# A change to a kernel

A Trainium2 kernel in raw Bass. Each change is traced through the code before it is run; then its result is given, and at the end why.

## The inputs

From the reference program:

~~~python
D_MODEL = 1024
BATCH = 1
SEQ = 512
DEPTH = 2
RMS_EPS = 1e-6
SSD_D_INNER = D_MODEL
SSD_HEAD_DIM = 64
SSD_HEADS = SSD_D_INNER // SSD_HEAD_DIM
SSD_GROUPS = 2
SSD_HEADS_PER_GROUP = SSD_HEADS // SSD_GROUPS
SSD_STATE = 128
SSD_CONV = 4
SSD_CONV_DIM = SSD_D_INNER + 2 * SSD_GROUPS * SSD_STATE
SSD_CHUNK = 128
SSD_NORM_EPS = 1e-5
RET_HEADS = 4
RET_QK_DIM = D_MODEL // 2
RET_V_DIM = D_MODEL
RET_QK_HEAD = RET_QK_DIM // RET_HEADS
RET_V_HEAD = RET_V_DIM // RET_HEADS
RET_CHUNK = 128
ROPE_BASE = 10000.0
IN_WIDTHS = (SSD_D_INNER, SSD_CONV_DIM, SSD_HEADS, RET_QK_DIM, RET_QK_DIM, RET_V_DIM, RET_V_DIM)
IN_PROJ_DIM = SSD_D_INNER + SSD_CONV_DIM + SSD_HEADS + 2 * RET_QK_DIM + 2 * RET_V_DIM
MIX_WIDTH = SSD_D_INNER + RET_V_DIM
RWKV_HEAD = 64
RWKV_HEADS = D_MODEL // RWKV_HEAD
RWKV_DECAY_LORA = 64
RWKV_A_LORA = 64
RWKV_GATE_LORA = 160
RWKV_LN_EPS = 64e-5
MOE_GROUPS = 4
MOE_EXPERTS_PER_GROUP = 4
MOE_EXPERTS = MOE_GROUPS * MOE_EXPERTS_PER_GROUP
~~~

The reference program's inputs, by name, type and shape:

~~~text
x: float32 [1, 512, 1024]
norm_mix_w: float32 [2, 1024]
norm_ffn_w: float32 [2, 1024]
norm_final_w: float32 [1024]
w_in_e: float32 [1, 1024, 5648]
ssd_conv_w: float32 [1, 4, 1536]
ssd_conv_b: float32 [1, 1536]
ssd_dt_bias: float32 [1, 16]
ssd_a_log: float32 [1, 16]
ssd_d: float32 [1, 16]
ssd_norm_w: float32 [1, 1024]
w_out_e: float32 [1, 2048, 1024]
rw_mu: float32 [1, 6, 1024]
rw_wr: float32 [1, 1024, 1024]
rw_wk: float32 [1, 1024, 1024]
rw_wv: float32 [1, 1024, 1024]
rw_wo: float32 [1, 1024, 1024]
rw_w0: float32 [1, 1024]
rw_w1: float32 [1, 1024, 64]
rw_w2: float32 [1, 64, 1024]
rw_a0: float32 [1, 1024]
rw_a1: float32 [1, 1024, 64]
rw_a2: float32 [1, 64, 1024]
rw_g1: float32 [1, 1024, 160]
rw_g2: float32 [1, 160, 1024]
rw_kk: float32 [1, 1024]
rw_ka: float32 [1, 1024]
rw_rk: float32 [1, 16, 64]
rw_lnx_w: float32 [1, 1024]
rw_lnx_b: float32 [1, 1024]
moe_wg: float32 [2, 1024, 4]
moe_bg: float32 [2, 4]
moe_we: float32 [2, 1024, 16]
moe_be: float32 [2, 16]
moe_w1: float32 [2, 16, 1024, 512]
moe_w3: float32 [2, 16, 1024, 512]
moe_w2: float32 [2, 16, 512, 1024]
~~~

## The kernel

This version passes the check below. Parts that the changes do not touch are left out, as marked.

~~~python
from contextlib import ExitStack
import concourse.bass as bass
import numpy as np
from concourse import mybir
ALU = mybir.AluOpType
ACT = mybir.ActivationFunctionType
F32 = mybir.dt.float32
I32 = mybir.dt.int32
U32 = mybir.dt.uint32
AX = mybir.AxisListType
P = 128
SEQ, D = 512, 1024
NT = SEQ // P
KD = D // P
HALF = 512
DEPTH = 2
RMS_EPS = 1e-6
S_HEADS, S_HD, S_GROUPS, S_N, S_CONV = 16, 64, 2, 128, 4
S_HPG = S_HEADS // S_GROUPS
XBC_BLOCKS = (D + 2 * S_GROUPS * S_N) // P
XPAD = SEQ + S_CONV - 1
R_HEADS, R_QK, R_V = 4, 128, 256
MOV = 4
W_HEADS, W_HD, W_LORA, G_LORA = 16, 64, 64, 160
LN_EPS = 64e-5
LOG_DECAY = -float(np.exp(-0.5))
GROUPS, EPG = 4, 4
EXPERTS, FF = GROUPS * EPG, 512
# ... lines 29 to 39 left out
TABLE = MAX_VISITS + 2
ROUTER_ROWS = 32
ROUTED = GROUPS + EXPERTS
# ... lines 43 to 48 stand in the diff
K0 = Q0 + R_HEADS * R_QK
V0 = K0 + R_HEADS * R_QK
G0 = V0 + D
# ... lines 52 to 54 left out
HK = KD // 2
# ... lines 56 to 65 left out
def shape_constants():
    i = np.arange(P)
    f = np.float32
    ident = np.eye(P)
    upto = (i[:, None] <= i[None, :])
    before = (i[:, None] < i[None, :])
    after = (i[:, None] > i[None, :])
# ... lines 73 to 83 left out
    common = np.concatenate([ident, upto, before, after, same_half, half_sel, visit, np.ones((P, P)), fold, slot_of, row_of, iota16, np.tile(head, (P, 1)), more, expert_step, row_half, -2 * visit - 1], 1).astype(f)
# ... lines 85 to 88 left out
    half = R_QK // 2
# ... lines 90 to 95 left out
C_IDENT, C_UPTO, C_BEFORE, C_AFTER, C_SAME = (P * n for n in range(5))
C_HALF = 5 * P
C_VISIT = C_HALF + 2
C_ONES = C_VISIT + TABLE
C_FOLD = C_ONES + P
C_SLOT = C_FOLD + GROUPS + EXPERTS
# ... lines 102 to 116 left out
    def __init__(self, engine, sem):
        self.engine, self.sem, self.n = engine, sem, 0
    def add(self, ins):
        ins.then_inc(self.sem, 1)
        self.n += 1
        return self.n
# ... lines 123 to 127 left out
    def wait(self, n=None):
# ... lines 129 to 132 left out
class Trunk:
    def __init__(self, nc):
        self.nc, self.phase_semaphores = nc, []
    def semaphore(self, name):
        self.phase_semaphores.append(self.nc.alloc_semaphore(name))
        return self.phase_semaphores[-1]
# ... lines 139 to 151 left out
    def load(self, sp):
        for j in range(4):
            sp.dma_start(self.room13[:, 1, 2 * j:2 * j + 2], self.w13[0, j]).then_inc(self.s_w13[j], 16)
        for j in range(2):
            sp.dma_start(self.room2[:, 1, 2 * j:2 * j + 2], self.w2[0, j]).then_inc(self.s_w2[j], 16)
class Norm:
    def __init__(self, t, tag, w_col, xn, ut, ms, banks, used=(None,) * NT, ffn=False):
        self.t, self.w_col, self.xn, self.ut, self.ms, self.banks, self.used = t, w_col, xn, ut, ms, banks, used
        self.s_ms, self.s_root, self.s_inv = (t.semaphore(f"{tag}_{n}") for n in ("ms", "root", "inverse"))
        self.s_part, self.s_copied = (t.semaphore(f"{tag}_{n}") for n in ("partial_logits", "logits_copied")) if ffn else (None, None)
        self.s_xn, self.s_tr, self.s_ev = (t.semaphore(f"{tag}_{n}") for n in ("xn", "transposed", "evacuated"))
    def mean_square(self, dve, m):
        t = self.t
        t.nc.vector.tensor_tensor_reduce(self.xn[:, m, :], t.h[:, m, :], t.h[:, m, :],
                                         1.0 / D, 0.0, ALU.mult, ALU.add, self.ms[:, m:m + 1]).then_inc(self.s_ms, 1)
    def root(self, act, m):
        act.wait_ge(self.s_ms, m + 1)
        self.t.nc.scalar.activation(self.ms[:, m:m + 1], self.ms[:, m:m + 1], ACT.Sqrt, bias=self.t.eps[:, 0:1]).then_inc(self.s_root, 1)
    def squares(self, act, m, ready, count):
        act.wait_ge(ready, count)
        self.t.nc.scalar.activation(self.xn[:, m, :], self.t.h[:, m, :], ACT.Square, accum_out=self.ms[:, m:m + 1]).then_inc(self.s_ms, 1)
    def root_of_sum(self, act, m):
        act.wait_ge(self.s_ms, m + 1)
        self.t.nc.scalar.activation(self.ms[:, m:m + 1], self.ms[:, m:m + 1], ACT.Sqrt, bias=self.t.eps[:, 0:1], scale=1.0 / D).then_inc(self.s_root, 1)
    def inverse(self, dve, m):
        dve.wait_ge(self.s_root, m + 1)
        self.t.nc.vector.reciprocal(self.ms[:, m:m + 1], self.ms[:, m:m + 1]).then_inc(self.s_inv, 1)
    def scale(self, act, m):
        act.wait_ge(self.s_inv, m + 1)
        self.t.nc.scalar.activation(self.xn[:, m, :], self.t.h[:, m, :], ACT.Copy, scale=self.ms[:, m:m + 1]).then_inc(self.s_xn, 1)
    def store(self, sp, layer):
        t = self.t
        for m in range(NT):
            sp.wait_ge(self.s_xn, m + 1)
            sp.dma_start(t.xrows[m * P:(m + 1) * P, :], self.xn[:, m, :]).then_inc(t.s_rows[layer], 16)
# ... lines 187 to 203 left out
    def scale_on_vector(self, dve, m):
        dve.wait_ge(self.s_inv, m + 1)
        self.t.nc.vector.tensor_scalar(self.xn[:, m, :], self.t.h[:, m, :], self.ms[:, m:m + 1], None, ALU.mult).then_inc(self.s_xn, 1)
# ... lines 207 to 214 left out
    def copy_parts(self, act, first, last):
        act.wait_ge(self.s_part, last)
        self.t.nc.scalar.activation(self.t.parts[:, first * P:last * P], self.t.bank[PARTS[first]][:, first * P:last * P], ACT.Copy).then_inc(self.s_copied, 1)
# ... lines 218 to 233 left out
        sem = lambda n: t.semaphore(f"combine{layer}_{n}")
        self.s_row = [sem(f"row{i}") for i in range(2 * NT)]
        self.s_mask, self.s_masked, self.s_spread, self.s_turned, self.s_kept, self.s_part, self.s_add = (
            sem(n) for n in ("mask", "masked", "spread", "turned", "kept", "last_part", "added"))
# ... lines 238 to 245 left out
        self.pos, self.n_all, self.turned, self.y, self.y2 = pos, n_all, turned, y, y2
# ... lines 247 to 250 left out
        slots = lambda blocks: wide(t.common[:, C_SLOT:C_SLOT + 32 * blocks].rearrange("p (s r) -> p s r", s=blocks).unsqueeze(1), P, NT, blocks, 32)
# ... lines 252 to 272 left out
        ch.add(nc.vector.scalar_tensor_tensor(out=self.rel[0], in0=self.gone, scalar=float(FAR), in1=self.pos[:, :, :], op0=ALU.mult, op1=ALU.add))
# ... lines 274 to 322 left out
        for half in range(2):
# ... lines 324 to 328 left out
    def __init__(self, t, c, tag, w_col, xn, ut, layer, rows, w_next):
        self.t, self.w_next = t, w_next.rearrange("(k p) n -> p k n", p=P)
        ms = c.enter_context(t.nc.sbuf_tensor(f"{tag}_ms", [P, NT], F32))
        self.norm = Norm(t, tag, w_col, xn, ut, ms, Combine.PAIRS)
        self.rows = Combine(t, layer, rows)
    def sync(self, sp):
        t = self.t
        sp.wait_ge(self.rows.s_row[2 * NT - 1], 16)
        for half in range(2):
            sp.dma_start(t.ring[half][:, :, :], self.w_next[:, :, half * HALF:(half + 1) * HALF]).then_inc(t.s_wr[half], 16)
# ... lines 339 to 353 left out
    def tensor(self, pe):
        for m in range(NT):
            self.norm.transposes(pe, m)
class FirstNorm:
# ... lines 358 to 361 left out
        ms = c.enter_context(t.nc.sbuf_tensor("mix0_ms", [P, NT], F32))
        self.norm = Norm(t, "mix0", t.col("mix0"), xn, ut, ms, [(2 * m, 2 * m + 1) for m in range(NT)])
        self.root_table = c.enter_context(t.nc.sbuf_tensor("mix0_root_table", [P, 1], F32))
        self.s_eps = t.semaphore("eps_set")
    def sync(self, sp):
# ... lines 367 to 370 left out
        for what in self.LOADS:
# ... lines 372 to 379 left out
            else:
                slot = int(what[1])
                kh, c0 = ((0, 2 * HALF), (1, 2 * HALF), (0, 0), (0, HALF))[slot]
                sp.dma_start(t.ring[slot // 2][:, slot % 2 * HK:(slot % 2 + 1) * HK, :], win[:, kh * HK:(kh + 1) * HK, X0 + c0:X0 + c0 + HALF]
                             ).then_inc(t.s_win[slot], 16)
    def scalar(self, act):
        t, a, norm = self.t, self.a, self.norm
        act.dma_start(t.common[:, :], a["common"]).then_inc(t.s_const, 16)
# ... lines 388 to 393 left out
    def vector(self, dve):
        t, norm = self.t, self.norm
        for i, eps in enumerate((RMS_EPS, 1e-5, LN_EPS)):
            t.nc.vector.memset(t.eps[:, i:i + 1], eps).then_inc(self.s_eps, 1)
        for m in range(NT):
# ... lines 399 to 409 stand in the diff
        for m in range(NT):
            self.norm.transposes(pe, m)
        pe.wait_ge(self.norm.s_ev, 2 * NT)
def in_proj_phase(t, a, xn, ut, s2, s3, s4, parts, xbc, xc, z, g, v, q, k, dt, bt, qr, kr, qt, kt, kd, tmp, a_dt, cum, ecum, ea):
    nc = t.nc
    win = a["w_in_e"][0].rearrange("(k p) n -> p k n", p=P)
    slots = [t.ring[i // 2][:, i % 2 * HK:(i % 2 + 1) * HK, :] for i in range(4)]
    early, late = slice(0, HALF // 2), slice(HALF // 2, SEQ)
    left = {"P1": ut[:, 0:HK, early], "P2": ut[:, HK:KD, early], "P3": s4, "P4": ut[:, HK:KD, late],
            "P5": ut[:, 0:HK, late], "P6": s2, "P7": s3}
    right = {"P1": "11", "P5": "12", "P3": "22", "P2": "21", "P6": "22", "P7": "11", "P4": "21"}
    steps = [("first", 0, None, 0), ("bands", 0, None, 0)] + [("x", 0, None, m) for m in range(NT)]
    for p in range(len(PAIRS)):
        for i, (prod, half) in enumerate((prod, half) for prod in PRODUCTS for half in range(2)):
# ... lines 424 to 434 left out
    made = {s: i + 1 for i, s in enumerate(s for s in steps if s[0] != "cum")}
    copied = {s: i + 1 for i, s in enumerate(s for s in steps if s[0] not in ("first", "cum") and s[2] not in ("P2", "P3", "P7"))}
    summed = {s: i + 1 for i, s in enumerate(("sum", p, c, half) for p in range(len(PAIRS)) for c in ("11", "12", "22") for half in range(2))}
    place = {0: {"11": 2, "12": 3, "22": 0, "21": 1}}
    for p in range(1, len(PAIRS)):
        old = place[p - 1]
        place[p] = {"11": old["12"], "12": old["22"], "22": old["11"], "21": old["21"]}
    loads = [0] * 4
    loaded = {("x", 0): 16, ("x", 1): 16}
# ... lines 444 to 446 left out
        for part in ("11", "12", "22", "21"):
# ... lines 448 to 460 left out
    def banks(p):
        return [(t.bank[6 * (p % 2) + half], t.bank[2 + half], t.bank[4 + half]) for half in range(2)]
    with ExitStack() as c:
        s_parts = t.semaphore("in_dt_parts")
        s_pe = t.semaphore("in_group")
        s_ev = t.semaphore("in_evacuated")
        s_add = t.semaphore("in_sums_added")
        s_left = t.semaphore("in_token_sums")
        s_t = t.semaphore("in_weight_sums")
        s_pad = t.semaphore("in_pad")
        s_dve = t.semaphore("in_dve")
        s_conv = t.semaphore("in_conv")
        s_silu = t.semaphore("in_silu")
# ... lines 474 to 480 left out
        block = c.enter_context(nc.Block())
# ... lines 482 to 484 left out
            def load(p, part):
                i, j = int(part[0]) - 1, int(part[1]) - 1
                kind, c0 = PAIRS[p][j]
                slot = place[p][part]
                sp.dma_start(slots[slot], win[:, i * HK:(i + 1) * HK, FIRST_COL[kind] + c0:FIRST_COL[kind] + c0 + HALF]).then_inc(t.s_win[slot], 16)
# ... lines 490 to 679 left out
                def landed(n):
                    pool.wait_ge(t.s_win[place[p][n]], loaded[(p, n)])
# ... lines 682 to 774 left out
    s4 = src[:, :, :].rearrange("p m (h d) -> p m h d", h=R_HEADS)
# ... lines 776 to 781 left out
        x1, x2, y1, y2 = s4[:, m, :, 0:h], s4[:, m, :, h:], d4[:, m, :, 0:h], d4[:, m, :, h:]
# ... lines 783 to 788 left out
        y1, y2 = d4[:, m, :, 0:h], d4[:, m, :, h:]
# ... lines 790 to 795 left out
        s_tr = t.semaphore("row_transposed")
        block = c.enter_context(nc.Block())
        @block.tensor
        def _(pe):
            for n, (m, b) in enumerate(todo):
                for j in range(4):
                    mm = nc.tensor.transpose(t.bank[n][:, j * P:(j + 1) * P], xc[:, 4 * b + j, m * P:(m + 1) * P], t.ident)
                mm.then_inc(s_tr, 1)
        @block.scalar
        def _(act):
            for n, (m, b) in enumerate(todo):
                if b == 0:
                    act.wait_ge(s_tr, n + 1)
                    nc.scalar.activation(xs[:, m, 0:HALF], t.bank[n][:, :], ACT.Copy)
        @block.vector
        def _(dve):
            for n, (m, b) in enumerate(todo):
                if b:
                    dve.wait_ge(s_tr, n + 1)
                    nc.vector.tensor_copy(xs[:, m, HALF:D], t.bank[n][:, :])
        @block.gpsimd
        def _(pool):
            nc.gpsimd.memset(t.zero[:, :], 0.0)
def retention_phase(t, qt, kt, kd, v, g, s, state, yraw, y, a_dt, mov):
    nc = t.nc
    gamma = [1.0 - 2.0 ** (-5.0 - h) for h in range(R_HEADS)]
    with ExitStack() as c:
# ... lines 823 to 832 left out
        ss = c.enter_context(nc.sbuf_tensor("ret_ss", [P, NT, R_HEADS], F32))
        block = c.enter_context(nc.Block())
# ... lines 835 to 866 left out
            def root(act, m):
                act.wait_ge(s_ms, R_HEADS * (m + 1))
                nc.scalar.activation(ss[:, m, :], ss[:, m, :], ACT.Sqrt, bias=t.eps[:, 0:1]).then_inc(s_rt, 1)
# ... lines 870 to 898 left out
        def _(dve):
# ... lines 900 to 906 left out
            def inverse(m):
                dve.wait_ge(s_rt, m + 1)
                nc.vector.reciprocal(ss[:, m, :], ss[:, m, :]).then_inc(s_rs, 1)
            def norm(m):
                dve.wait_ge(s_rs, m + 1)
                for h in range(R_HEADS):
                    hs = slice(h * R_V, (h + 1) * R_V)
                    nc.vector.scalar_tensor_tensor(out=y[:, m, hs], in0=yraw[:, m, hs], scalar=ss[:, m, h:h + 1],
                                                   in1=g[:, m, hs], op0=ALU.mult, op1=ALU.mult)
            for m in range(NT):
# ... lines 917 to 935 left out
                if m:
                    squares(m - 1)
                if m >= 2:
                    inverse(m - 2)
            inverse(NT - 2)
# ... lines 941 to 947 stand in the diff
    nh = NT * S_HEADS
    with ExitStack() as c:
        s_seg = t.semaphore("ssd_segments")
        s_e = t.semaphore("ssd_decays")
        s_cb = t.semaphore("ssd_scores")
        s_cbm = t.semaphore("ssd_scores_masked")
# ... lines 954 to 959 left out
        s_h = t.semaphore("ssd_state")
        s_t = t.semaphore("ssd_y_read")
        s_dve = t.semaphore("ssd_dve")
        s_pool = t.semaphore("ssd_pool")
        s_skip = t.semaphore("ssd_skip")
# ... lines 965 to 975 stand in the diff
                m, gr = steps[u]
                if u >= MOV:
                    pe.wait_ge(s_mov, S_HPG * (u - MOV + 1))
                for i in range(2):
                    if u:
                        pe.wait_ge(s_e, 2 * (u - 1) + i + 1)
                    nc.tensor.matmul(t.bank[i][:, :], t.common[:, C_AFTER:C_AFTER + P], mov[:, u % MOV, i * HALF:(i + 1) * HALF],
                                     start=True, stop=True).then_inc(s_seg, 1)
                if u >= 2:
                    pe.wait_ge(s_cbm, u - 1)
                ms = slice(m * P, (m + 1) * P)
                nc.tensor.matmul(t.bank[2 + 2 * (u % 2)][:, 0:P], xc[:, KD + gr, ms], xc[:, KD + S_GROUPS + gr, ms],
                                 start=True, stop=True).then_inc(s_cb, 1)
            front(0)
            for u, (m, gr) in enumerate(steps):
# ... lines 991 to 996 stand in the diff
                    pe.wait_ge(s_t, u - 1)
                for h in range(S_HPG):
                    mm = nc.tensor.matmul(t.bank[5 + u % 2][:, h * S_HD:(h + 1) * S_HD], e[:, u % 2, h, :],
                                          xdt[:, u % 2, h * S_HD:(h + 1) * S_HD], start=True, stop=True)
                if m + 1 < NT:
                    if u:
                        pe.wait_ge(s_h, u)
                    mm = nc.tensor.matmul(t.bank[7][:, :], bt[:, m, gr * P:(gr + 1) * P], xde[:, u % 2, :], start=True, stop=True)
                if m:
                    pe.wait_ge(s_h, u - 1)
# ... lines 1007 to 1012 stand in the diff
                m, gr = steps[u]
                act.wait_ge(s_gate, u + 1)
                nc.scalar.activation(y1[:, u % 2, :], y[:, m, gr * w:(gr + 1) * w], ACT.Square, accum_out=ss[:, u:u + 1]).then_inc(s_ms, 1)
            for u, (m, gr) in enumerate(steps):
                if u >= 2:
                    act.wait_ge(s_y, u - 1)
                for i in range(2):
                    act.wait_ge(s_seg, 2 * u + i + 1)
                    nc.scalar.activation(e[:, u % 2, 4 * i:4 * i + 4, :].rearrange("p h n -> p (h n)"), t.bank[i][:, :], ACT.Exp).then_inc(s_e, 1)
                if u + MOV < len(steps):
                    for h in range(S_HPG):
# ... lines 1024 to 1029 stand in the diff
                squares(act, u)
            act.wait_ge(s_ms, len(steps))
            nc.scalar.activation(ss[:, :], ss[:, :], ACT.Sqrt, bias=t.eps[:, 1:2], scale=1.0 / w).then_inc(s_rs, 1)
            act.wait_ge(s_rs, 2)
# ... lines 1034 to 1040 stand in the diff
            for u, (m, gr) in enumerate(steps):
                c0 = m * S_HEADS + gr * S_HPG
                x = xs[:, m, gr * w:(gr + 1) * w].rearrange("p (h d) -> p h d", h=S_HPG)
                xd = xdt[:, u % 2, :].rearrange("p (h d) -> p h d", h=S_HPG)
# ... lines 1045 to 1051 left out
                if 0 < m < NT - 1:
                    pool.wait_ge(s_h, u - 1)
                    nc.gpsimd.tensor_tensor(decayed[:, gr, :].rearrange("p (h d) -> p h d", h=S_HPG),
                                            state[:, gr, :].rearrange("p (h d) -> p h d", h=S_HPG),
# ... lines 1056 to 1061 stand in the diff
            def tail(u):
                m, gr = steps[u]
                c0 = m * S_HEADS + gr * S_HPG
                gs = slice(gr * w, (gr + 1) * w)
# ... lines 1066 to 1070 left out
                if m + 1 < NT:
                    if m:
                        dve.wait_ge(s_dec, u - 1)
                        nc.vector.tensor_tensor(state[:, gr, :], decayed[:, gr, :], t.bank[7][:, :], ALU.add).then_inc(s_h, 1)
                    else:
                        nc.vector.tensor_copy(state[:, gr, :], t.bank[7][:, :]).then_inc(s_h, 1)
                if m:
# ... lines 1078 to 1081 left out
                    nc.vector.tensor_tensor(yy, yy, t.bank[5 + u % 2][:, :], ALU.add).then_inc(s_t, 1)
                else:
                    nc.vector.tensor_tensor(yy, xs[:, m, gs], t.bank[5 + u % 2][:, :], ALU.add).then_inc(s_t, 1)
                dve.wait_ge(s_t, u + 1)
                nc.vector.tensor_tensor(y[:, m, gs], yy, z[:, m, gs], ALU.mult).then_inc(s_gate, 1)
            for u in range(len(steps)):
                dve.wait_ge(s_cb, u + 1)
                if u >= 2:
                    dve.wait_ge(s_m, u - 1)
                nc.vector.tensor_tensor(cbm[:, u % 2, :], t.bank[2 + 2 * (u % 2)][:, 0:P], t.common[:, C_UPTO:C_UPTO + P], ALU.mult).then_inc(s_cbm, 1)
                dve.wait_ge(s_cbm, u + 1)
                dve.wait_ge(s_e, 2 * (u + 1))
                nc.vector.tensor_tensor(e[:, u % 2], e[:, u % 2], wide(cbm[:, u % 2, :].unsqueeze(1), P, S_HPG, P), ALU.mult).then_inc(s_m, 1)
                if u:
                    tail(u - 1)
            tail(len(steps) - 1)
            dve.wait_ge(s_rs, 1)
            nc.vector.reciprocal(ss[:, :], ss[:, :]).then_inc(s_rs, 1)
            dve.wait_ge(s_rs, 2)
# ... lines 1101 to 1193 stand in the diff
    chain.link(nc.vector.tensor_tensor(cand, x, wide(mx.unsqueeze(2), *shape), ALU.is_equal))
    chain.link(nc.vector.scalar_tensor_tensor(out=cand, in0=cand, scalar=-32.0, in1=wide(iota.unsqueeze(1), *shape),
                                              op0=ALU.mult, op1=ALU.add))
    chain.link(nc.vector.tensor_reduce(least, cand, AX.X, ALU.min))
    chain.link(nc.vector.tensor_tensor(onehot, cand, wide(least.unsqueeze(2), *shape), ALU.is_equal))
def ffn_norm(t, c, layer, banks, used):
    A = views(t, AT_FFN, [("ut", (KD, SEQ)), ("xn", (NT, D)), ("padded", (NT * ROUTED // EPG * PADDED,)), ("parts", (SEQ,))])
    t.parts = A["parts"]
    t.padded = A["padded"].rearrange("p (m g e) -> p m g e", m=NT, e=PADDED)
    return Norm(t, f"ffn{layer}", t.col(f"ffn{layer}"), A["xn"], A["ut"], t.ffn_ms, banks, used, ffn=True)
def moe(t, a, layer, first, ending):
# ... lines 1205 to 1211 left out
    A = views(t, AT_FFN, [("ut", (KD, SEQ)), ("xn", (NT, D))])
# ... lines 1213 to 1217 left out
    ut, bank = A["ut"], t.bank
# ... lines 1219 to 1221 left out
    with ExitStack() as c:
        sem = lambda n: t.semaphore(f"moe{layer}_{n}")
        s_exp, s_route, s_pick, s_prefix, s_rank = (sem(n) for n in ("exp", "route", "picked", "prefixes", "ranked"))
# ... lines 1225 to 1232 left out
        s_used, s_h, s_silu, s_u = sem("w13_used"), sem("hidden"), sem("silu"), sem("gated")
# ... lines 1234 to 1242 left out
        place = sb("place", [P, NT, lists * EPG])
# ... lines 1244 to 1249 left out
        prod, over = (sb(n, [P, NT, EXPERTS]) for n in ("prod", "over"))
# ... lines 1251 to 1273 left out
        after = ending(t, c)
        ending_rows = after.rows
        ending_rows.bind(A["ut"], pos, n_all, views(t, AT_ROWS, [("turned", (4, SEQ))])["turned"], b["y"], b["y2"])
        block = c.enter_context(nc.Block())
        halves = t.xrows.rearrange("r (h n) -> (r h) n", h=2)
        large_rows, small_rows = t.xg[0:REGION, :], t.xg[REGION:REGION + MAX_VISITS * SMALL, :]
        before, ones = t.common[:, C_BEFORE:C_BEFORE + P], t.common[:, C_ONES:C_ONES + P]
# ... lines 1281 to 1747 left out
    low, top = slice(0, W_LORA), slice(W_LORA, P)
# ... lines 1749 to 1753 left out
        sem = lambda n: t.semaphore(f"rw_{n}")
        s_w = [sem(f"weights{i}") for i in range(2)]
        s_lora, s_gate = sem("lora_loaded"), sem("gate_loaded")
        s_scaled, s_tanh = sem("mix_scaled"), sem("tanh")
        s_xj, s_pe, s_ev, s_one, s_dve = sem("mix"), sem("group"), sem("evacuated"), sem("one_minus_mu"), sem("proj_dve")
# ... lines 1759 to 1761 left out
        first = Diagonal(t, "rw", u)
        block = c.enter_context(nc.Block())
# ... lines 1764 to 1862 left out
            def evacuate(i, dst, func, rows=P, bias=0.0):
                act.wait_ge(s_pe, i + 1)
                kw = {} if func is ACT.Copy else {"bias": bias}
                nc.scalar.activation(dst, t.bank[i % BANKS][0:rows, :], func, **kw).then_inc(s_ev, 1)
# ... lines 1867 to 1980 left out
                nc.vector.scalar_tensor_tensor(out=kkn[:, b, :], in0=k[:, b, :], scalar=t.col("kk")[:, b:b + 1], in1=root,
                                               op0=ALU.mult, op1=ALU.mult).then_inc(s_inv, 1)
# ... lines 1983 to 2023 left out
    def __init__(self, t, tag, u):
        self.t, self.u = t, u
        self.s_product, self.s_evacuated = t.semaphore(f"{tag}_diagonal"), t.semaphore(f"{tag}_diagonal_evacuated")
        self.s_step, self.s_solved = t.semaphore(f"{tag}_elimination"), t.semaphore(f"{tag}_solved")
        self.turned, self.solved = (u[n].rearrange("p (c n) -> p c n", c=B32) for n in ("turned", "solved"))
# ... lines 2029 to 2040 left out
    def evacuate(self, act, banks):
        act.wait_ge(self.s_product, 1)
        for rr in range(2):
            self.t.nc.scalar.activation(self.u["diag"][:, rr * HALF:(rr + 1) * HALF], self.t.bank[banks[rr]][:, :], ACT.Copy).then_inc(self.s_evacuated, 1)
# ... lines 2045 to 2054 left out
        part = self.u["diag"][:, 0:n * w].rearrange("p (i c) -> p i c", i=n)
# ... lines 2056 to 2067 left out
            t.semaphore(f"{tag}_{n}") for n in ("norm", "centred", "squares", "var", "root", "bonus_v", "y_done"))
# ... lines 2069 to 2090 left out
    def scale(self, m):
        nc = self.t.nc
        self.dve.wait_ge(self.s_rt, self.begun(m) + 1)
        self.ch.link(nc.vector.reciprocal(self.var[:, m, :], self.var[:, m, :]))
        self.ch.link(nc.vector.tensor_tensor(self.heads(self.y[:, m, :]), self.heads(self.y[:, m, :]), self.per_head(self.var[:, m, :]), ALU.mult))
# ... lines 2096 to 2114 left out
    steps = [(m, p) for m in range(NT) for p in range(2)]
# ... lines 2116 to 2127 left out
    half = lambda rr: slice(64 * rr, 64 * rr + 64)
    quarter = lambda i: slice(B * i, B * i + B)
    with ExitStack() as c:
        sem = lambda n: t.semaphore(f"scan_{n}")
# ... lines 2132 to 2138 left out
        s_up, s_up_e, s_y, s_y_e, s_st = (sem(n) for n in ("update", "update_added", "y", "y_evacuated", "state"))
        block = c.enter_context(nc.Block())
# ... lines 2141 to 2461 left out
    LAST = NT - 1
    with ExitStack() as c:
        sem = lambda n: t.semaphore(f"out_{n}")
        s_tr, s_ev, s_pe, s_add = sem("transposed"), sem("evacuated"), sem("product"), sem("added")
        normed = HeadNorm(t, c, "out", y, v, g, lnw, lnb, sq, keep)
        norm = ffn_norm(t, c, 1, [(2 * (m % 2), 1 + 2 * (m % 2)) for m in range(NT)], (None, None, 0, 1))
        block = c.enter_context(nc.Block())
        @block.sync
        def _(sp):
            sp.wait_ge(normed.s_y, 1)
            first.load(sp)
            norm.store(sp, 1)
        @block.gpsimd
        def _(pool):
            normed.squares(pool, LAST)
# ... lines 2477 to 2599 left out
    def tensor(self, pe):
        pass
# ... lines 2602 to 2647 left out
AT_FFN = 32832
RING = 2 * KD * HALF
def trunk(nc, a, out):
    with ExitStack() as c:
        t = Trunk(nc)
        sb = lambda name, shape, dt=F32: c.enter_context(nc.sbuf_tensor(name, shape, dt))
# ... lines 2654 to 2664 left out
        t.arena = sb("arena", [P, ARENA])
        t.bank = [c.enter_context(nc.psum_tensor(f"bank{i}", [P, HALF], F32)) for i in range(8)]
        t.ident = t.common[:, C_IDENT:C_IDENT + P]
# ... lines 2668 to 2674 stand in the diff
        t.s_layer0 = c.enter_context(nc.semaphore("layer0_loaded"))
        t.s_wr = [c.enter_context(nc.semaphore(f"w_r_loaded{i}")) for i in range(2)]
        t.s_clear = c.enter_context(nc.semaphore("slots_cleared"))
        t.xg, t.xrows = a["xg"], a["xrows"]
        ring = views(t, 0, [("r0", (KD, HALF)), ("r1", (KD, HALF))])
        t.ring = [ring["r0"], ring["r1"]]
        at = RING
        A = views(t, at, [("ut", (KD, SEQ)), ("xbc", (XBC_BLOCKS, XPAD)), ("xc", (XBC_BLOCKS, SEQ)), ("z", (NT, D)), ("g", (NT, D)),
# ... lines 2683 to 2685 left out
        at_ut, at_xbc = at, at + KD * SEQ
# ... lines 2687 to 2694 left out
        low = views(t, at_tmp, [("s2", (HK, SEQ // 2)), ("s3", (HK, SEQ // 2))])
        s4 = t.zero[:, :].rearrange("p (k n) -> p k n", k=HK)
# ... lines 2697 to 2700 left out
        xs = views(t, at_ut, [("xs", (NT, D))])["xs"]
# ... lines 2702 to 2704 left out
        yr = views(t, at_xc, [("yr", (NT, D))])["yr"]
        yraw = views(t, 0, [("yraw", (NT, D))])["yraw"]
        S3 = views(t, at_xbc, [("mov", (MOV, S_HPG * P)), ("y1", (2, HALF)), ("cbm", (2, P))])
        retention_phase(t, qt, kt, R["kd"], A["v"], A["g"], T["s"], T2["state"], yraw, yr, A["a_dt"], S3["mov"])
# ... lines 2709 to 2722 stand in the diff
        moe(t, a, 0, first, lambda t, c: CombinedNorm(t, c, "mix1", t.col("mix1"), xn1, ut1, 0, rows0, a["rw_wr"][0]))
        first = rwkv(t, a)
        F = views(t, 0, [("y", (NT, D)), ("free", (NT, D)), ("rows", (2 * NT, D))])
        moe(t, a, 1, first, lambda t, c: CombinedFinal(t, c, a, out, t.zero, F["rows"], F["y"]))
def kernel(**inputs):
# ... lines 2728 to 2735 left out
    common, layer0 = shape_constants()
# ... lines 2737 to 2767 left out
~~~

## The check

Each version is built for the chip and then run in the instruction-level simulator with its race detector on. The run must end, and the outputs must be finite and agree with the reference within bounds. A version can fail by a data race, a semaphore race, a deadlock, NaN or inf, wrong values, a read of memory that it has not written, or a refusal by the build. The simulator fills memory that was never written with NaN and refuses most reads of bytes that still belong to an earlier tile.

## Change 1, to the kernel above

~~~diff
--- before.py
+++ after.py
@@ -43,6 +43,7 @@
 PADDED = 3 * EPG - 2
 PARTS, LOGITS = (5, 5, 5, 6), 4
 AT_W13 = 0
+AT_W2_FREE = AT_W13 + 2 * KD * 2 * FF + 2 * FF // P * D - D
 Z0, X0 = 0, D
 DT0 = X0 + XBC_BLOCKS * P
 Q0 = DT0 + S_HEADS
@@ -399,11 +400,11 @@
             dve.wait_ge(t.s_x[m], 16)
             norm.mean_square(dve, m)
             norm.inverse(dve, m)
-            if m == 1:
+            if m == 2:
                 dve.wait_ge(t.s_const, 2 * 16)
-            if m:
-                norm.evacuate(dve, m - 1)
-        norm.evacuate(dve, NT - 1)
+                norm.evacuate(dve, 0)
+        for m in range(1, NT):
+            norm.evacuate(dve, m)
         dve.wait_ge(norm.s_ev, 2 * NT)
     def tensor(self, pe):
         pe.wait_ge(self.t.s_const, 2 * 16)
@@ -941,7 +942,198 @@
             squares(NT - 1)
             inverse(NT - 1)
             norm(NT - 1)
-def ssd_phase(t, xc, xs, bt, z, dt, a_dt, mov, ecum, e, xdt, xde, state, decayed, y1, cbm, y, next_weights):
+class OutProjection:
+    ORDER = [("P1", 0), ("P1", 1), ("P5", 0), ("P5", 1), ("P3", 0), ("P3", 1), ("P2", 0), ("P2", 1), ("P6", 0), ("P6", 1), ("P7", 0), ("P7", 1),
+             ("P4", 0), ("P4", 1)]
+    LAST = ORDER[:10] + [("P7", 0), ("P4", 0), ("P7", 1), ("P4", 1)]
+    SOURCES = 2
+    TURNED = (6, 7)
+    GOES_TO = {"P1": "11", "P5": "22", "P3": "12", "P2": "11", "P6": "12", "P7": "22", "P4": "21"}
+    def __init__(self, t, c, a, y, yr, mt, early_sums, late_sums, first):
+        self.t, self.y, self.yr, self.mt, self.first = t, y, yr, mt, first
+        self.w = a["w_out_e"][0].rearrange("(j k p) n -> j p k n", p=P, k=KD)
+        sem = lambda n: t.semaphore(f"wout_{n}")
+        self.s_yr, self.s_yr_ev, self.s_scaled, self.s_tr, self.s_ev = sem("yr_turned"), sem("yr_kept"), sem("ssd_scaled"), sem("turned"), sem("kept")
+        self.s_pe, self.s_add, self.s_t, self.s_left = sem("product"), sem("added"), sem("weight_sums"), sem("token_sums")
+        self.norm = ffn_norm(t, c, 0, [(2 * (m % 2), 2 * (m % 2) + 1) for m in range(NT)], (None, None, 0, 1))
+        self.slots = [t.ring[i // 2][:, i % 2 * HK:(i % 2 + 1) * HK, :] for i in range(4)]
+        self.made = {(p, prod, half): i + 1 for i, (p, prod, half) in enumerate(
+            (p, prod, half) for p in range(self.SOURCES) for prod, half in (self.ORDER if p == 0 else self.LAST))}
+        self.added = self.made
+        self.place = {0: {"11": 0, "12": 1, "22": 2, "21": 3}}
+        old = self.place[0]
+        self.place[1] = {"11": old["12"], "12": old["22"], "22": old["11"], "21": old["21"]}
+        loads, self.loaded = [0] * 4, {}
+        for p in range(self.SOURCES):
+            for part in ("11", "12", "22", "21"):
+                loads[self.place[p][part]] += 16
+                self.loaded[(p, part)] = loads[self.place[p][part]]
+        early, late = slice(0, HALF // 2), slice(HALF // 2, SEQ)
+        self.left = []
+        for p, (s2, s3, s4) in enumerate((early_sums, late_sums)):
+            low, high = (mt[:, (1 - p) * KD + i * HK:(1 - p) * KD + (i + 1) * HK, :] for i in range(2))
+            self.left.append({"P1": low[:, :, early], "P2": high[:, :, early], "P3": s4, "P4": high[:, :, late], "P5": low[:, :, late], "P6": s2, "P7": s3})
+        self.right = {"P1": "11", "P5": "12", "P3": "22", "P2": "21", "P6": "22", "P7": "11", "P4": "21"}
+    def load(self, sp, p, part):
+        i, j = int(part[0]) - 1, int(part[1]) - 1
+        slot = self.place[p][part]
+        sp.dma_start(self.slots[slot], self.w[1 - p][:, i * HK:(i + 1) * HK, j * HALF:(j + 1) * HALF]).then_inc(self.t.s_wout[slot], 16)
+    def sync(self, sp):
+        for part in ("11", "12", "22", "21"):
+            self.load(sp, 0, part)
+        sp.wait_ge(self.s_pe, self.made[(0, "P5", 1)])
+        sp.wait_ge(self.s_t, 2)
+        self.load(sp, 1, "11")
+        sp.wait_ge(self.s_pe, self.made[(0, "P6", 1)])
+        sp.wait_ge(self.s_t, 4)
+        self.load(sp, 1, "12")
+        sp.wait_ge(self.s_pe, self.made[(0, "P7", 1)])
+        self.load(sp, 1, "22")
+        sp.wait_ge(self.s_pe, self.made[(0, "P4", 1)])
+        self.load(sp, 1, "21")
+        self.first.load(sp)
+        self.norm.store(sp, 0)
+    def turn_retention(self, pe, k):
+        t = self.t
+        if k:
+            pe.wait_ge(self.s_yr_ev, 2 * k)
+        for i, bank in enumerate((2, 4)):
+            for m in range(2):
+                mm = t.nc.tensor.transpose(t.bank[bank][:, (m + 1) * P:(m + 2) * P], self.yr[:, 2 * i + m, k * P:(k + 1) * P], t.ident)
+            mm.then_inc(self.s_yr, 1)
+    def keep_retention(self, act, k):
+        for i, bank in enumerate((2, 4)):
+            act.wait_ge(self.s_yr, 2 * k + i + 1)
+            self.t.nc.scalar.activation(self.mt[:, KD + k, 2 * i * P:(2 * i + 2) * P], self.t.bank[bank][:, P:3 * P], ACT.Copy).then_inc(self.s_yr_ev, 1)
+    def banks(self, p, half):
+        return self.t.bank[6 * p + half], self.t.bank[2 + half], self.t.bank[4 + half]
+    def product(self, pe, p, prod, half):
+        t, nc = self.t, self.t.nc
+        a_bank, c_bank, b_bank = self.banks(p, half)
+        bank = {"P5": c_bank, "P3": c_bank, "P2": b_bank}.get(prod, a_bank)
+        begins = prod in ("P1", "P5", "P2")
+        part = self.right[prod]
+        if prod in ("P1", "P3", "P2"):
+            pe.wait_ge(t.s_wout[self.place[p][part]], self.loaded[(p, part)])
+        if prod in ("P5", "P6", "P7", "P4"):
+            pe.wait_ge(self.s_t, 4 * p + {"P5": 1, "P6": 2, "P7": 3, "P4": 4}[prod])
+        if prod in ("P5", "P3"):
+            pe.wait_ge(self.s_left, 4 * p + (2 if prod == "P5" else 4))
+        if p and prod in ("P5", "P2"):
+            pe.wait_ge(self.s_add, self.added[(0, "P3" if prod == "P5" else "P2", half)])
+        if p and prod == "P1":
+            pe.wait_ge(self.s_ev, KD)
+        if prod in ("P3", "P6", "P7", "P4"):
+            pe.wait_ge(self.s_add, self.added[(p, {"P3": "P5", "P6": "P1", "P7": "P6", "P4": "P7"}[prod], half)])
+        u, w = self.left[p][prod], self.slots[self.place[p][part]]
+        for kk in range(HK):
+            mm = nc.tensor.matmul(bank[:, :], u[:, kk, half * P:(half + 1) * P], w[:, kk, :],
+                                  start=begins and kk == 0, stop=kk == HK - 1, skip_group_check=not begins)
+        mm.then_inc(self.s_pe, 1)
+    def tensor(self, pe):
+        t, norm = self.t, self.norm
+        pe.wait_ge(self.s_yr_ev, 2 * KD)
+        for i, (prod, half) in enumerate(self.ORDER):
+            self.product(pe, 0, prod, half)
+            if 4 <= i < 4 + KD:
+                n = i - 4
+                if n == 0:
+                    pe.wait_ge(self.s_scaled, NT * S_GROUPS)
+                if n >= 2:
+                    pe.wait_ge(self.s_ev, n - 1)
+                for m in range(NT):
+                    mm = t.nc.tensor.transpose(t.bank[self.TURNED[n % 2]][:, m * P:(m + 1) * P], self.y[:, m, n * P:(n + 1) * P], t.ident)
+                mm.then_inc(self.s_tr, 1)
+        for prod, half in self.LAST:
+            self.product(pe, 1, prod, half)
+            if (prod, half) == ("P7", 0):
+                norm.transposes(pe, 0)
+            if (prod, half) == ("P7", 1):
+                pe.wait_ge(self.s_add, self.added[(1, "P3", 1)])
+                norm.transposes(pe, 1)
+                norm.transposes(pe, 2)
+        norm.partial_logits(pe, 0, 0)
+        norm.partial_logits(pe, 0, 1)
+        norm.unscaled_transposes(pe, NT - 1, self.s_add, len(self.added))
+        norm.partial_logits(pe, 0, 2)
+        norm.partial_logits(pe, 0, 3)
+        norm.fold_logits(pe, 0, NT - 1, 1)
+        norm.fold_logits(pe, NT - 1, NT, 2)
+    def scalar(self, act):
+        t, norm = self.t, self.norm
+        for n in range(KD):
+            act.wait_ge(self.s_tr, n + 1)
+            t.nc.scalar.activation(self.mt[:, n, :], t.bank[self.TURNED[n % 2]][:, :], ACT.Copy, scale=t.col("ssdn")[:, n:n + 1]).then_inc(self.s_ev, 1)
+        for m in range(NT - 1):
+            norm.root(act, m)
+            norm.scale(act, m)
+        norm.squares(act, NT - 1, self.s_add, len(self.added))
+        norm.root_of_sum(act, NT - 1)
+        norm.copy_parts(act, 0, NT - 1)
+        norm.copy_parts(act, NT - 1, NT)
+    def token_sums(self, engine, owner, p):
+        left = self.left[p]
+        early_low, early_high, late_low, late_high = left["P1"], left["P2"], left["P5"], left["P4"]
+        owner.tensor_tensor(left["P7"], early_low, late_low, ALU.subtract).then_inc(self.s_left, 1)
+        engine.wait_ge(self.s_left, 4 * p + 1)
+        owner.tensor_tensor(late_low, late_low, late_high, ALU.add).then_inc(self.s_left, 1)
+        engine.wait_ge(self.s_left, 4 * p + 2)
+        owner.tensor_tensor(left["P6"], late_low, early_low, ALU.subtract).then_inc(self.s_left, 1)
+        engine.wait_ge(self.s_left, 4 * p + 3)
+        owner.tensor_tensor(left["P3"], early_high, left["P6"], ALU.subtract).then_inc(self.s_left, 1)
+    def gpsimd(self, pool):
+        t, nc = self.t, self.t.nc
+        for p in range(self.SOURCES):
+            part = {n: self.slots[slot] for n, slot in self.place[p].items()}
+            def landed(n):
+                pool.wait_ge(t.s_wout[self.place[p][n]], self.loaded[(p, n)])
+            landed("11")
+            landed("12")
+            nc.gpsimd.tensor_tensor(part["12"], part["12"], part["11"], ALU.subtract).then_inc(self.s_t, 1)
+            if p == 0:
+                pool.wait_ge(self.s_yr_ev, 2 * KD)
+                self.token_sums(pool, nc.gpsimd, 0)
+            landed("22")
+            pool.wait_ge(self.s_t, 4 * p + 1)
+            pool.wait_ge(self.s_pe, self.made[(p, "P3", 1)])
+            nc.gpsimd.tensor_tensor(part["22"], part["22"], part["12"], ALU.subtract).then_inc(self.s_t, 1)
+            pool.wait_ge(self.s_t, 4 * p + 2)
+            pool.wait_ge(self.s_pe, self.made[(p, "P1", 1)])
+            nc.gpsimd.tensor_tensor(part["11"], part["22"], part["11"], ALU.subtract).then_inc(self.s_t, 1)
+            landed("21")
+            pool.wait_ge(self.s_pe, self.made[(p, "P2", 1)])
+            nc.gpsimd.tensor_tensor(part["21"], part["21"], part["22"], ALU.subtract).then_inc(self.s_t, 1)
+    def add(self, dve, p, prod, half):
+        a_bank, c_bank, b_bank = self.banks(p, half)
+        bank = {"P5": c_bank, "P3": c_bank, "P2": b_bank}.get(prod, a_bank)
+        i, j = (int(n) - 1 for n in self.GOES_TO[prod])
+        dve.wait_ge(self.s_pe, self.made[(p, prod, half)])
+        part = self.t.h[:, 2 * i + half, j * HALF:(j + 1) * HALF]
+        self.t.nc.vector.tensor_tensor(part, part, bank[:, :], ALU.add).then_inc(self.s_add, 1)
+    def vector(self, dve):
+        t, norm = self.t, self.norm
+        def squares(m, last):
+            dve.wait_ge(self.s_add, self.added[last])
+            norm.mean_square(dve, m)
+        for prod, half in self.ORDER:
+            self.add(dve, 0, prod, half)
+        dve.wait_ge(self.s_ev, KD)
+        self.token_sums(dve, t.nc.vector, 1)
+        t.nc.vector.memset(t.padded, -3e38)
+        for prod, half in self.LAST:
+            self.add(dve, 1, prod, half)
+            if prod == "P6":
+                squares(half, (1, "P6", half))
+                norm.inverse(dve, half)
+            if (prod, half) == ("P4", 0):
+                squares(2, (1, "P4", 0))
+                norm.inverse(dve, 2)
+                norm.evacuate(dve, 0)
+        for m in range(1, NT):
+            norm.evacuate(dve, m)
+        norm.inverse(dve, NT - 1)
+        norm.scale_on_vector(dve, NT - 1)
+def ssd_phase(t, xc, xs, bt, z, dt, a_dt, mov, ecum, e, xdt, xde, state, decayed, y1, cbm, y, ending):
     nc = t.nc
     steps = [(m, gr) for m in range(NT) for gr in range(S_GROUPS)]
     w = S_HPG * S_HD
@@ -965,11 +1157,11 @@
         s_ms = t.semaphore("ssd_ms")
         s_rs = t.semaphore("ssd_rs")
         ss = c.enter_context(nc.sbuf_tensor("ssd_ss", [P, len(steps)], F32))
+        out = ending(t, c)
         block = c.enter_context(nc.Block())
         @block.sync
         def _(sp):
-            for n in range(2):
-                sp.dma_start(t.ring[n], next_weights[n]).then_inc(t.s_wout[n], 16)
+            out.sync(sp)
         @block.tensor
         def _(pe):
             def front(u):
@@ -991,6 +1183,7 @@
                 ms = slice(m * P, (m + 1) * P)
                 if u + 1 < len(steps):
                     front(u + 1)
+                out.turn_retention(pe, u)
                 pe.wait_ge(s_m, u + 1)
                 pe.wait_ge(s_x, u + 1)
                 if u >= 2:
@@ -1007,6 +1200,10 @@
                     pe.wait_ge(s_t, u)
                     mm = nc.tensor.matmul(t.bank[3][:, :], xc[:, KD + S_GROUPS + gr, ms], state[:, gr, :], start=True, stop=True)
                 mm.then_inc(s_y, 1)
+            pe.wait_ge(s_cbm, len(steps))
+            pe.wait_ge(s_t, len(steps))
+            pe.wait_ge(s_h, len(steps) - S_GROUPS)
+            out.tensor(pe)
         @block.scalar
         def _(act):
             def squares(act, u):
@@ -1024,6 +1221,7 @@
                         col = (u + MOV) * S_HPG + h
                         nc.scalar.activation(mov[:, u % MOV, h * P:(h + 1) * P], t.common[:, C_UPTO:C_UPTO + P], ACT.Copy,
                                              scale=a_dt[:, col:col + 1]).then_inc(s_mov, 1)
+                out.keep_retention(act, u)
                 if u >= 2:
                     squares(act, u - 2)
             for u in range(len(steps) - 2, len(steps)):
@@ -1034,7 +1232,8 @@
             for u, (m, gr) in enumerate(steps):
                 if u % 2:
                     gs = slice(gr * w, (gr + 1) * w)
-                    nc.scalar.activation(y[:, m, gs], y[:, m, gs], ACT.Copy, scale=ss[:, u:u + 1])
+                    nc.scalar.activation(y[:, m, gs], y[:, m, gs], ACT.Copy, scale=ss[:, u:u + 1]).then_inc(out.s_scaled, 1)
+            out.scalar(act)
         @block.gpsimd
         def _(pool):
             ch = Chain(pool, s_pool)
@@ -1056,6 +1255,8 @@
                                             wide(ecum[:, nh + c0:nh + c0 + S_HPG].unsqueeze(2), P, S_HPG, S_HD), ALU.mult).then_inc(s_dec, 1)
                 nc.gpsimd.tensor_tensor(x, x, wide(t.row("dskip")[:, gr * S_HPG:(gr + 1) * S_HPG].unsqueeze(2), P, S_HPG, S_HD),
                                         ALU.mult).then_inc(s_skip, 1)
+            pool.wait_ge(s_seg, 2 * len(steps))
+            out.gpsimd(pool)
         @block.vector
         def _(dve):
             ch = Chain(dve, s_dve)
@@ -1101,93 +1302,8 @@
             for u, (m, gr) in enumerate(steps):
                 if u % 2 == 0:
                     gs = slice(gr * w, (gr + 1) * w)
-                    nc.vector.tensor_scalar(y[:, m, gs], y[:, m, gs], ss[:, u:u + 1], None, ALU.mult)
-def proj_phase(t, tag, srcs, scales, mt, chunks, ring, w_sem, ffn_layer, first):
-    nc = t.nc
-    n_half = len(srcs)
-    with ExitStack() as c:
-        s_tr = t.semaphore(f"{tag}_transposed")
-        s_ev = t.semaphore(f"{tag}_evacuated")
-        s_pe = t.semaphore(f"{tag}_group")
-        s_add = t.semaphore(f"{tag}_added")
-        s_use = t.semaphore(f"{tag}_chunk_used")
-        norm = ffn_norm(t, c, ffn_layer, [(2 * (m % 2), 2 * (m % 2) + 1) for m in range(NT)], (None, None, 0, 1))
-        block = c.enter_context(nc.Block())
-        banks = n_half * KD
-        @block.sync
-        def _(sp):
-            for n in range(2, len(chunks)):
-                half, part = divmod(n - 2, n_half)
-                if part == n_half - 1:
-                    sp.wait_ge(s_pe, NT * (half + 1))
-                else:
-                    sp.wait_ge(s_use, half + 1)
-                sp.dma_start(ring[n % 2], chunks[n]).then_inc(w_sem[n % 2], 16)
-            sp.wait_ge(s_pe, 2 * NT - 1)
-            first.load(sp)
-            norm.store(sp, ffn_layer)
-        @block.tensor
-        def _(pe):
-            for n in range(banks):
-                if n >= 8:
-                    pe.wait_ge(s_ev, n - 7)
-                for m in range(NT):
-                    mm = nc.tensor.transpose(t.bank[n % 8][:, m * P:(m + 1) * P], srcs[n // KD][:, m, (n % KD) * P:(n % KD + 1) * P], t.ident)
-                mm.then_inc(s_tr, 1)
-            pe.wait_ge(s_ev, banks)
-            for n in range(len(chunks)):
-                half, part = divmod(n, n_half)
-                pe.wait_ge(w_sem[n % 2], 16 * (n // 2 + 1))
-                for m in range(NT):
-                    for kk in range(KD):
-                        mm = nc.tensor.matmul(t.bank[4 * half + m][:, :], mt[:, part * KD + kk, m * P:(m + 1) * P],
-                                              ring[n % 2][:, kk, :], start=part == 0 and kk == 0,
-                                              stop=part == n_half - 1 and kk == KD - 1)
-                    if part == n_half - 1:
-                        mm.then_inc(s_pe, 1)
-                    elif m == NT - 1:
-                        mm.then_inc(s_use, 1)
-                    if n == len(chunks) - 1 and m:
-                        norm.transposes(pe, m - 1)
-            norm.partial_logits(pe, ffn_layer, 0)
-            norm.partial_logits(pe, ffn_layer, 1)
-            norm.unscaled_transposes(pe, NT - 1, s_add, 2 * NT)
-            norm.partial_logits(pe, ffn_layer, 2)
-            norm.partial_logits(pe, ffn_layer, 3)
-            norm.fold_logits(pe, 0, NT - 1, 1)
-            norm.fold_logits(pe, NT - 1, NT, 2)
-        @block.scalar
-        def _(act):
-            for n in range(0, banks):
-                act.wait_ge(s_tr, n + 1)
-                sc = scales[n // KD]
-                nc.scalar.activation(mt[:, n, :], t.bank[n % 8][:, :], ACT.Copy,
-                                     scale=1.0 if sc is None else sc[:, n % KD:n % KD + 1]).then_inc(s_ev, 1)
-            for m in range(NT - 1):
-                norm.root(act, m)
-                norm.scale(act, m)
-            norm.squares(act, NT - 1, s_add, 2 * NT)
-            norm.root_of_sum(act, NT - 1)
-            norm.copy_parts(act, 0, NT - 1)
-            norm.copy_parts(act, NT - 1, NT)
-        @block.vector
-        def _(dve):
-            nc.vector.memset(t.padded, -3e38)
-            for half in range(2):
-                for m in range(NT):
-                    dve.wait_ge(s_pe, NT * half + m + 1)
-                    hs = t.h[:, m, half * HALF:(half + 1) * HALF]
-                    nc.vector.tensor_tensor(hs, hs, t.bank[4 * half + m][:, :], ALU.add).then_inc(s_add, 1)
-                    if half and m < NT - 1:
-                        dve.wait_ge(s_add, NT + m + 1)
-                        norm.mean_square(dve, m)
-                        norm.inverse(dve, m)
-                        if m:
-                            norm.evacuate(dve, m - 1)
-            for m in range(NT - 2, NT):
-                norm.evacuate(dve, m)
-            norm.inverse(dve, NT - 1)
-            norm.scale_on_vector(dve, NT - 1)
+                    nc.vector.tensor_scalar(y[:, m, gs], y[:, m, gs], ss[:, u:u + 1], None, ALU.mult).then_inc(out.s_scaled, 1)
+            out.vector(dve)
 def first_max(nc, chain, onehot, x, mx, least, cand, iota):
     shape = [P, NT, x.shape[2]]
     chain.link(nc.vector.tensor_reduce(mx, x, AX.X, ALU.max))
@@ -2668,7 +2784,7 @@
         t.col = lambda n: t.cols[:, COLS[n][0]:COLS[n][0] + COLS[n][1]]
         t.row = lambda n: t.rows[:, ROWS[n][0]:ROWS[n][0] + ROWS[n][1]]
         t.s_win = [c.enter_context(nc.semaphore(f"w_in_loaded{i}")) for i in range(4)]
-        t.s_wout = [c.enter_context(nc.semaphore(f"w_out_loaded{i}")) for i in range(2)]
+        t.s_wout = [c.enter_context(nc.semaphore(f"w_out_loaded{i}")) for i in range(4)]
         t.s_rows = [c.enter_context(nc.semaphore(f"rows_stored{i}")) for i in range(DEPTH)]
         t.s_x = [c.enter_context(nc.semaphore(f"x_loaded{m}")) for m in range(NT)]
         t.s_const, t.s_more = c.enter_context(nc.semaphore("constants_loaded")), c.enter_context(nc.semaphore("more_constants_loaded"))
@@ -2709,14 +2825,16 @@
         S1 = views(t, at_q, [("e", (2, S_HPG, P)), ("xdt", (2, HALF)), ("xde", (2, HALF))])
         S2 = views(t, at_tmp, [("state", (S_GROUPS, HALF)), ("decayed", (S_GROUPS, HALF))])
         ys = A["v"]
-        w = a["w_out_e"][0].rearrange("(j k p) n -> j p k n", p=P, k=KD)
-        w_out = [w[j][:, :, n * HALF:(n + 1) * HALF] for n in range(2) for j in range(2)]
-        ssd_phase(t, A["xc"], xs, A["bt"], A["z"], A["dt"], A["a_dt"], S3["mov"], A["ecum"], S1["e"], S1["xdt"], S1["xde"],
-                  S2["state"], S2["decayed"], S3["y1"], S3["cbm"], ys, w_out)
         mt = views(t, at_z, [("mt", (2 * KD, SEQ))])["mt"]
+        token = (HK, SEQ // 2)
+        O1 = views(t, at_xbc, [("s2", token), ("s3", token), ("s4", token)])
+        O2 = views(t, AT_FFN + 2 * KD * SEQ + NT * ROUTED // EPG * PADDED + SEQ, [("s2", token), ("s3", token)])
+        O3 = views(t, AT_W2_FREE, [("s4", token)])
         t.recycle_semaphores()
         first = FirstExpert(t, a, 0)
-        proj_phase(t, "wout", [ys, yr], [t.col("ssdn"), None], mt, w_out, t.ring, t.s_wout, 0, first)
+        out_projection = lambda t, c: OutProjection(t, c, a, ys, yr, mt, (O1["s2"], O1["s3"], O1["s4"]), (O2["s2"], O2["s3"], O3["s4"]), first)
+        ssd_phase(t, A["xc"], xs, A["bt"], A["z"], A["dt"], A["a_dt"], S3["mov"], A["ecum"], S1["e"], S1["xdt"], S1["xde"],
+                  S2["state"], S2["decayed"], S3["y1"], S3["cbm"], ys, out_projection)
         xn1 = views(t, RING + 7 * KD * SEQ, [("xn", (NT, D))])["xn"]
         ut1 = views(t, RING, [("ut", (KD, SEQ))])["ut"]
         rows0 = views(t, RING, [("rows", (2 * NT, D))])["rows"]
~~~

### Trace

1. Hunks in order.
 - A constant `AT_W2_FREE`.
 - FirstNorm: `evacuate(dve, 0)` moves to m==2, the others after the loop.
 - New class `OutProjection`: ring slots, `s_wout[0..3]`, all eight banks, `mt`, sum buffers, `t.h`.
 - `ssd_phase`: takes `ending`; sync, PE, ACT, Pool and DVE get hooks; `turn_retention` uses banks 2 and 4.
 - `proj_phase` removed.
 - `s_wout` goes from 2 to 4 semaphores.
 - trunk: `mt`, O1, O2, O3 are built, and `recycle_semaphores` and `FirstExpert` move before `ssd_phase`.

2. `AT_W2_FREE` = 2*8*2*512 + (1024//128)*1024 - 1024 = 16384 + 8192 - 1024 = 23552 columns. O3 `s4` has 4*256 = 1024 columns, so it covers 23552..24576. This is the last row of a region sized for two w2 slots. It returns in step 8.

3. FirstNorm. The mix0 banks are `(2*m, 2*m+1)`, so no two m share one. DVE runs mean_square and inverse for m = 0, 1, 2, evacuates 0, then handles m=3, then evacuates 1..3. ACT's root and scale of m need only DVE's work of the same m. PE's transposes of m=0 need s_xn 1, reached before DVE's m==2 evacuation, and the `s_const` wait still precedes the first evacuation. Nothing waits in a circle.

4. Does the weight schedule deadlock or overwrite live data? For p=0 the slots are 11→0, 12→1, 22→2, 21→3.
 - Pool subtracts 11 from 12 (s_t=1). P5 waits s_t 1 and s_left 2.
 - P3 waits s_left 4. Pool then waits `s_pe` 6 (P3, half 1), makes 22-12 (s_t=2), makes 11 after P1 (s_t=3), and 21 after P2 (s_t=4).
 - Reload (1,"11") goes into slot 1 after s_pe 4 and s_t 2, so P5 and the subtraction have read it. (1,"12") into slot 2 waits s_pe 10 (P6) and s_t 4. (1,"22") into slot 0 waits P7 at 12. (1,"21") into slot 3 waits P4 at 14.
 These close. In the last source, DVE's `squares(2)` follows the add of (P4,0), which PE issues before (P7,1) and `transposes(2)`; PE reaches (P4,1) after that. No cycle appears.

5. Are the aliased sums safe in source 0? In the arena the views from ut on start at 8192, with ut to 12288, xbc 12*515 = 6180 to 18468, xc to 24612, z to 28708, g to 32804. O1 takes 12288..15360, which lies under `mov` (12288..16384). Pool's `pool.wait_ge(s_seg, 2 * len(steps))` demands 16, the last segment matmul, so the mov reads are over. `mt[:, KD+k]` lies over g, whose readers finished in the retention block. `mt[:, 0:KD]` lies over z and is written only after PE's `s_scaled` 8, hence after every gate. These accesses are ordered.

6. `turn_retention(u)` on PE writes columns 128..383 of both bank 2 and bank 4, directly after `front(u + 1)`. The scores use columns 0..127 of `t.bank[2 + 2 * (u % 2)]`, and DVE reads them in `nc.vector.tensor_tensor(cbm[:, u % 2, :], t.bank[2 + 2 * (u % 2)][:, 0:P], ...)`. Is that read ordered with the transposes?
 - u=0: PE does front(0) (s_cb=1, bank 2), front(1) (waits s_e only; s_cb=2, bank 4), then turn(0), which has no wait because k=0. DVE may start cbm(0) on bank 2 once s_cb is 1. The next PE wait that covers cbm(0) is `pe.wait_ge(s_m, u + 1)`, after the transposes. Front(1)'s s_e waits are for ACT's Exp(0) and say nothing about DVE.
 - u=3: front(4) waits s_cbm 3, so cbm(2) is over; turn(3) waits s_yr_ev 6 from ACT. cbm(3) on bank 4 needs only s_cb 4 and s_m 2, and may run beside the transposes into bank 4.
 - u=7: there is no front; turn(7) waits s_yr_ev 14; cbm(7) on bank 4 is again unordered.
 So a TensorE write and a VectorE read touch one bank, on all four quadrants, with nothing between them. The Trainium skill's PSUM page says two engines on the same bank and quadrant collide even at disjoint columns, and that the guard must be per bank × quadrant, not per address.

7. Does another line order ACT's reads? `keep_retention(u)` reads banks 2 and 4 on ACT. The next score write there, front(u+2), waits s_e for both Exps of u+1, which ACT issues after keep(u). ACT's queue is FIFO, so that side closes. ACT may still read bank 2 or 4 while DVE reads scores there. That pairing is also unordered and is a collision by the same page. In earlier code the scores alternate between two banks, and `PARTS = (5, 5, 5, 6)` puts the last logits part in another bank, as bank-level care would require.

8. Source 1's `s4` at 23552..24576: who else writes there? `OutProjection.sync` waits s_pe 14, issues (1,"21"), then calls `self.first.load(sp)`. That load writes `self.room2[:, 1, 2 * j:2 * j + 2]` for j = 0 and 1, so rows 0..3 of slot 1. The lines that place `room2` are left out. If it follows w13 at 16384 with four rows of 1024 per slot, slot 1 is 20480..24576 and its last row is exactly `s4`. DVE writes `s4` in `token_sums(..., 1)` after s_ev 8, and PE reads it in P3 of source 1, whose s_pe values are 19 and 20. The DMA needs only 14. With that placement it would overwrite a live operand without an order. This one depends on unseen lines.

9. O2 starts at 32832 + 8192 + 200 + 512 = 41736 and ends at 43784. DVE writes it after s_ev 8, which follows all SSD matmuls on PE. The arena's size is not printed, so the end cannot be checked. The removed `proj_phase` padded memset reappears after the s_ev wait, and its chunk waits are replaced by those in step 4.

10. Forecast. Step 6 uses printed lines only and holds from the first step of the SSD loop: an unordered PE write against a DVE read in one PSUM bank. Step 8 is a probable second fault of the same kind, an SBUF write by DMA against a matmul operand. No deadlock or shape fault was found to come earlier. The expected failure is a data race, most likely the bank conflict on banks 2 and 4. The doubt is whether the detector compares whole banks or only overlapping columns, together with the unseen placement of `room2`.

Verdict before the run: it fails with a data race (chance of passing: 27 in 100).

### Result

The version failed with a data race.

~~~text
PsumBankConflict: PSUM bank conflict (core 0): PE WRITE(bank2) and the earlier DVE READ(bank2) both use PSUM bank 2, partitions 0-31, and nothing orders them: the earlier instruction is DVE instruction #226 and engine PE is only synchronized with DVE instructions through #225.
Prior Instruction I-2431 : DVE TensorTensor wait:S[ssd_scores]>=1 out=[dt.float32@arena_set+17408:[[44800, 128], [1, 128]]] in=[dt.float32@bank2_set:[[512, 128], [1, 128]], dt.float32@common_set+128:[[1186, 128], [1, 128]]] op=AluOpType.mult  update:S[ssd_scores_masked]++1
Current Instruction I-1694 :  PE Matmult out=[dt.float32@bank2_set+128:[[512, 128], [1, 128]]] in=[dt.float32@common_set:[[1186, 128], [1, 128]], dt.float32@arena_set+18468:[[44800, 128], [1, 128]]] start_tensor_calc=True stop_tensor_calc=True is_transpose=True tile_size=(128, 128) tile_position=(0, 0) 
~~~

## Trying a fix

Step 6 found this: at u=0 the transpose into bank2 columns 128 up (I-1694) passes DVE #226 (I-2431), the `cbm` read waiting for ssd_scores 1. `turn_retention(u)` needs both banks' reads finished, `s_cbm` u+2. Steps 7 and 8 name further unordered pairs.

~~~diff
--- before.py
+++ after.py
@@ -992,4 +992,5 @@
         sp.wait_ge(self.s_pe, self.made[(0, "P4", 1)])
         self.load(sp, 1, "21")
+        sp.wait_ge(self.s_pe, self.made[(1, "P3", 1)])
         self.first.load(sp)
         self.norm.store(sp, 0)
@@ -1109,4 +1110,6 @@
         i, j = (int(n) - 1 for n in self.GOES_TO[prod])
         dve.wait_ge(self.s_pe, self.made[(p, prod, half)])
+        if prod == "P6":
+            dve.wait_ge(self.s_add, self.added[(p, "P3", half)])
         part = self.t.h[:, 2 * i + half, j * HALF:(j + 1) * HALF]
         self.t.nc.vector.tensor_tensor(part, part, bank[:, :], ALU.add).then_inc(self.s_add, 1)
@@ -1184,4 +1187,5 @@
                 if u + 1 < len(steps):
                     front(u + 1)
+                pe.wait_ge(s_cbm, min(u + 2, len(steps)))
                 out.turn_retention(pe, u)
                 pe.wait_ge(s_m, u + 1)
~~~

`cbm(u+1)` needs only `front(u+1)` and `tail(u-1)`, both independent of the waiting step. `cbm(u+2)` follows `keep_retention(u)` through `s_e` and `s_cb`, so ACT and DVE reads separate too. The expert load now follows the last read of the second `s4`, and the P6 add follows the P3 add into the same part of `t.h`. No circle appears; left-out lines and aliased regions may still hide a fault. Chance of passing: 77 in 100.

The patched version passed the check.

The run confirms that the three waits together bring no deadlock or reported race; it was not run on a chip. The `s_cbm` wait cures the bank fault for step 7's reads too, and gives up overlap between score masking and retention transposes. "Steps 7 and 8 name further unordered pairs" is too firm for step 8, which guesses at left-out lines. The load and P6 waits are unproven alone and may only add order.

## Why change 1 failed

The rule that decides the case goes by bank and 32-partition quadrant, not by column; the Trainium skill's PSUM page states it. The passing kernel had scores alone in banks 2 and 4 during this loop, guarded by `pe.wait_ge(s_cbm, u - 1)`. A chip would be harmed if the two overlap: the skill page measures a TensorE write against a VectorE read as `PSUM_COLLISION` with wrong data (not run).

The trace in hindsight. The forecast was right, and step 6 decided it. The message settles step 10's doubt: disjoint columns in one bank are refused. Its arena row of 44800 also closes step 9, since O2 ends at 43784.

Step 7's pairing of ACT and DVE reads was never shown as a failure; in the patched version `cbm(u+1)` ends before `turn_retention(u)`, and `cbm(u+2)` follows ACT's read. Step 8 rested on the left-out placement of `room2` and stays likely only. The patched version orders that load behind the last read of the second `s4`, wherever `room2` lies.

To carry over. When new TensorE writes borrow free columns of a PSUM bank that another engine still reads, look for an order between that reader and each such write, by a direct wait or through another engine, trip 0 included. A wait on a different reader does not give it: the `s_yr_ev` wait under `if k:` covers ACT's reads and not DVE's. Count by bank and quadrant, not by columns.
